# A change to a kernel

A Trainium2 kernel in Tile. Each change is traced through the code before it is run; then its result is given, and at the end why.

## The inputs

From the reference program:

~~~python
D_MODEL = 1024
BATCH = 1
SEQ = 512
DEPTH = 1
DEC_BATCH = 1
DEC_SEQ = 64
PAST_LEN = 512
CHUNK = 64
HEAD_DIM = 64
A_HEADS = 8
B_HEADS = 8
IDX_HEADS = 4
IDX_DIM = 64
TOPK_MAX = 256
ROPE_THETA = 500000.0
ROT_DIM = HEAD_DIM // 4
Q_BLOCK = 128
N_GROUPS = 4
EXPERTS_PER_GROUP = 8
N_EXPERTS = N_GROUPS * EXPERTS_PER_GROUP
TOP_K_EXPERTS = 2
D_EXPERT = 256
N_BRANCHES = 2
RMS_EPS = 1e-6
A_WIDTH = A_HEADS * HEAD_DIM
B_WIDTH = B_HEADS * HEAD_DIM
IN_WIDTH = 3 * A_WIDTH + IDX_HEADS * IDX_DIM + IDX_DIM + IDX_HEADS + 3 * B_WIDTH + N_BRANCHES * D_MODEL
kernel_name = 'hybrid_dsa_stickbreak_hmoe_stream_step'
_drawn_inputs = setup_inputs
def setup_inputs(seed: int = 0) -> dict:
    key = jax.random.key(seed)
    ks = jax.random.split(key, 26)
    def nrm(k, shape, scale=1.0):
        return jax.random.normal(k, shape, jnp.float32) * scale
    return {
        'x_prompt': nrm(ks[0], (BATCH, SEQ, D_MODEL)),
        'x_sample': nrm(ks[1], (DEC_BATCH, DEC_SEQ, D_MODEL)),
        'cache_a_k': nrm(ks[2], (DEPTH, DEC_BATCH, PAST_LEN, A_HEADS, HEAD_DIM)),
        'cache_a_v': nrm(ks[3], (DEPTH, DEC_BATCH, PAST_LEN, A_HEADS, HEAD_DIM)),
        'cache_a_kidx': nrm(ks[4], (DEPTH, DEC_BATCH, PAST_LEN, IDX_DIM)),
        'cache_b_k': nrm(ks[5], (DEPTH, DEC_BATCH, PAST_LEN, B_HEADS, HEAD_DIM)),
        'cache_b_v': nrm(ks[6], (DEPTH, DEC_BATCH, PAST_LEN, B_HEADS, HEAD_DIM)),
        'c_prompt': nrm(ks[7], (BATCH, D_MODEL)),
        'c_sample': nrm(ks[8], (DEC_BATCH, D_MODEL)),
        'w_ada': nrm(ks[9], (DEPTH, D_MODEL, 6 * D_MODEL), 0.5 * D_MODEL ** -0.5),
        'b_ada': nrm(ks[10], (DEPTH, 6 * D_MODEL), 0.02),
        'norm1_g': 1.0 + nrm(ks[11], (DEPTH, D_MODEL), 0.02),
        'w_in': nrm(ks[12], (DEPTH, D_MODEL, IN_WIDTH), D_MODEL ** -0.5),
        'qnorm_g': 1.0 + nrm(ks[13], (DEPTH, HEAD_DIM), 0.02),
        'knorm_g': 1.0 + nrm(ks[14], (DEPTH, HEAD_DIM), 0.02),
        'w_up_a': nrm(ks[15], (DEPTH, A_WIDTH, D_MODEL), A_WIDTH ** -0.5),
        'w_up_b': nrm(ks[16], (DEPTH, B_WIDTH, D_MODEL), B_WIDTH ** -0.5),
        'w_out': nrm(ks[17], (DEPTH, D_MODEL, D_MODEL), D_MODEL ** -0.5),
        'norm2_g': 1.0 + nrm(ks[18], (DEPTH, D_MODEL), 0.02),
        'w_rg': nrm(ks[19], (DEPTH, D_MODEL, N_GROUPS), D_MODEL ** -0.5),
        'b_rg': nrm(ks[20], (DEPTH, N_GROUPS), 0.01),
        'w_re': nrm(ks[21], (DEPTH, D_MODEL, N_EXPERTS), D_MODEL ** -0.5),
        'b_re': nrm(ks[22], (DEPTH, N_EXPERTS), 0.01),
        'w_e_gate': nrm(ks[23], (DEPTH, N_EXPERTS, D_MODEL, D_EXPERT), D_MODEL ** -0.5),
        'w_e_up': nrm(ks[24], (DEPTH, N_EXPERTS, D_MODEL, D_EXPERT), D_MODEL ** -0.5),
        'w_e_down': nrm(ks[25], (DEPTH, N_EXPERTS, D_EXPERT, D_MODEL), D_EXPERT ** -0.5),
    }
def setup_inputs(seed=0):
    import zlib
    import numpy as np
    out = dict(_drawn_inputs(seed))
    spreads = {}
    factors = {'cache_a_k': 2.903,
     'cache_a_kidx': 2.841,
     'cache_b_k': 8.0,
     'cache_b_v': 3.18,
     'norm1_g': 2.896,
     'qnorm_g': 8.0,
     'knorm_g': 2.926,
     'norm2_g': 5.411,
     'b_rg': 8.0,
     'b_re': 8.0}
    for name, (base, spread) in spreads.items():
        noise = np.random.default_rng([zlib.crc32(name.encode()), seed]).standard_normal(out[name].shape)
        drawn = base * np.exp(spread * noise) if base else spread * noise
        out[name] = jnp.asarray(drawn.astype(out[name].dtype))
    for name, factor in factors.items():
        out[name] = (out[name] * factor).astype(out[name].dtype)
    return out
~~~

## The kernel

This version passes the check below. Parts that the changes do not touch are left out, as marked.

~~~python
from contextlib import ExitStack
import numpy as np
import concourse.bass as bass
import concourse.tile as tile
from concourse import mybir
from concourse._compat import with_exitstack
F32 = mybir.dt.float32
F32R = mybir.dt.float32r
BF = mybir.dt.bfloat16
I32 = mybir.dt.int32
AF = mybir.ActivationFunctionType
ALU = mybir.AluOpType
AX = mybir.AxisListType
PSUM = bass.MemoryType.PSUM
DRAM = bass.MemoryType.DRAM
D = 1024
SEQ = 512
DEC = 64
PAST = 512
NTOK = SEQ + DEC
NT = 5
EPS = 1e-6
KD = 8
CQA, CKA, CVA, CQI, CQB, CKB, CVB, CG = 0, 512, 1024, 1536, 1860, 2372, 2884, 3396
NEG = -1.0e30
SCORE_OUT = -1.0e38
SCORE_TAKEN = -3.0e38
CAP = 64
NE = 32
FE = 256
OVROWS = 512
NSLOT = NE * CAP
MAXOV = 17
EMPTY = 4096.0
def rows(t):
    return 128 if t < 4 else 64
@with_exitstack
def body(ctx, tc, I, O):
    nc = tc.nc
    pe, dve, act, pool, sp = nc.tensor, nc.vector, nc.scalar, nc.gpsimd, nc.sync
    def open_pool(**kw):
        cm = tc.tile_pool(**kw)
        return cm, cm.__enter__()
    const = ctx.enter_context(tc.tile_pool(name="const", bufs=1))
    work = ctx.enter_context(tc.tile_pool(name="work", bufs=2))
    small = ctx.enter_context(tc.tile_pool(name="small", bufs=4))
    ps = ctx.enter_context(tc.tile_pool(name="ps", bufs=1, space=PSUM))
    dram = ctx.enter_context(tc.tile_pool(name="dram", bufs=1, space=DRAM))
    def bank(tag, bufs):
        return lambda name: ps.tile([128, 512], F32, name=name, tag=tag, bufs=bufs)
    mm_ps, s_ps, tp_ps, av_ps = bank("mm", 2), bank("s", 3), bank("tp", 2), bank("av", 1)
    ident = const.tile([128, 128], F32, name="ident")
    sp.dma_start(ident, I["c_ident"])
    csil = const.tile([16, 128], F32, name="csil")
    sp.dma_start(csil[0:8], I["c_prompt"].rearrange("o (k p) -> (o k) p", p=128))
    sp.dma_start(csil[8:16], I["c_sample"].rearrange("o (k p) -> (o k) p", p=128))
    prow = const.tile([64, 128], F32, name="prow")
# ... lines 58 to 60 left out
    mod_d = dram.tile([2, 4, 1024], F32, name="mod_d")
    ye_d = dram.tile([2 * NTOK, D], F32, name="ye_d")
    ov_d = dram.tile([128, 4], I32, name="ov_d")
    ovf_d = dram.tile([128, 1], F32, name="ovf_d")
    identb = const.tile([128, 128], BF, name="identb")
    dve.tensor_copy(identb, ident)
    pwm = const.tile([128, 8], F32, name="pwm")
    dve.memset(pwm, -0.5)
    zero1 = const.tile([128, 1], F32, name="zero1")
    dve.memset(zero1, 0.0)
    sel0 = const.tile([128, 128], BF, name="sel0")
    dve.memset(sel0, 0.0)
    dve.memset(sel0[0:64, 64:128], NEG)
    wix = const.tile([128, NT, 4], F32, name="wix")
    def evac(i, out, in_):
        if i % 2 == 0:
            act.copy(out, in_)
        else:
            dve.tensor_copy(out, in_)
    def rstd_of(ssq, n, scale, name):
        r = small.tile([128, 8], F32, name=name, tag="rstd")
        p = ssq.shape[0]
        pool.tensor_scalar(r[:p, :n], ssq, scale, EPS, op0=ALU.mult, op1=ALU.add)
        pool.tensor_tensor(r[:p, :n], r[:p, :n], pwm[:p, :n], op=ALU.pow)
        return r[:p, :n]
# ... lines 86 to 89 left out
    cl = const.tile([128, KD, 2, 16], F32, name="cl")
    dve.tensor_copy(cl, tpc[:, 0:16].rearrange("p (g k) -> p k g", g=2)[:, :, :, None].to_broadcast([128, KD, 2, 16]))
    prT = const.tile([128, 64], F32, name="prT")
    dve.tensor_copy(prT, tpc[:, 64:128])
    w8 = ctx.enter_context(tc.tile_pool(name="w8", bufs=1, side="right"))
    V_cm, Vp = open_pool(name="V", bufs=1, side="right")
    wada = I["w_ada"][0].rearrange("(k p) n -> p k n", p=128)
    def ada_step(p, c0, k, pl=None):
        w = (pl or w8).tile([128, 2048], F32, name="wa", tag="raw", bufs=4 if pl else 2)
        sp.dma_start(w, wada[:, k, c0:c0 + 2048])
        for j in range(4):
            pe.matmul(p[32 * j:32 * j + 32, :], cl[:, k].rearrange("p g r -> p (g r)"),
                      w[:, j * 512:(j + 1) * 512], start=(k == 0), stop=(k == KD - 1))
    def ada_rows(p, pl):
        m = pl.tile([128, 512], F32, name="modrow", tag="modrow", bufs=1)
        dve.tensor_copy(m, p)
        return m
    hT_cm, hTp = open_pool(name="hT", bufs=1)
    hT = hTp.tile([128, KD, 1216], F32R, name="hT")
    HP, HS, LS, LP = 0, 512, 576, 640
    x_cm, xp = open_pool(name="xp", bufs=1)
    xnT = xp.tile([128, KD, NTOK], F32, name="xnT")
    xt = {}
    def load_x(t):
        r = rows(t)
        xt[t] = xp.tile([128, D], F32, name="x", tag="x", bufs=3)
        sp.dma_start(xt[t][:r], I["x_prompt"][0, t * 128:t * 128 + r] if t < 4 else I["x_sample"][0])
    def turn_x(t):
        r = rows(t)
        x = xt[t]
        sq = xp.tile([128, D], BF, name="sq", tag="sq", bufs=1)
        ss = small.tile([128, 1], F32, name="ss", tag="ss")
# ... lines 122 to 131 left out
    mod1 = const.tile([128, 2, 2, 8], F32, name="mod1")
    s1 = const.tile([128, 2, 8], F32, name="s1")
    wa0 = {}
    def load_ada(hf, k):
        w = wa0[hf, k] = xp.tile([128, 2, 512], F32, name="wa0", tag="raw", bufs=8)
        sp.dma_start(w, wada[:, k, 0:2048].rearrange("p (v n) -> p v n", v=2)[:, :, hf * 512:(hf + 1) * 512])
    def ada_first(hf):
# ... lines 139 to 144 left out
        m = xp.tile([128, 256], F32, name="m0", tag="m0", bufs=1)
# ... lines 146 to 155 left out
    rope = const.tile([128, NT, 32], F32, name="rope")
    sp.dma_start(rope[:, 0:4, :], I["c_rope"][0:512].rearrange("(t p) c -> p t c", p=128))
    sp.dma_start(rope[0:64, 4, :], I["c_rope"][512:576])
    trib = const.tile([128, 192], BF, name="trib")
    trib_f = xp.tile([128, 192], F32, name="trib_f", tag="modrow", bufs=1)
    sp.dma_start(trib_f, I["c_causal"])
    dve.tensor_scalar(trib, trib_f, -1.0e9, None, op0=ALU.mult)
    gq = const.tile([128, 2, 64], F32, name="gq")
    sp.dma_start(gq[:, 0, :], I["qnorm_g"].to_broadcast([128, 64]))
    sp.dma_start(gq[:, 1, :], I["knorm_g"].to_broadcast([128, 64]))
    def split_weights(src, n, pool_=None, tags=("raw", "whi", "wlo"), bufs=2, slow=()):
        wp = pool_ or w8
        kk = src.shape[0] // 128
        raw = wp.tile([128, kk, n], F32, name="raw", tag=tags[0], bufs=bufs)
        sp.dma_start(raw, src.rearrange("(k p) n -> p k n", p=128))
        hi = wp.tile([128, kk, n], F32R, name="whi", tag=tags[1], bufs=bufs)
        lo = wp.tile([128, kk, n], F32R, name="wlo", tag=tags[2], bufs=bufs)
        for a in range(0, kk, 2):
            act.copy(hi[:, a:a + 2], raw[:, a:a + 2])
            (pool if a in slow else dve).tensor_tensor(lo[:, a:a + 2], raw[:, a:a + 2], hi[:, a:a + 2].bitcast(F32),
                                                       op=ALU.subtract)
        return hi, lo
    def norm_in(k):
        h = xp.tile([128, NTOK], F32, name="h", tag="h", bufs=3)
        for g, a, b in ((0, 0, 512), (1, 512, 576)):
            (pool if k % 4 in (1, 2) else dve).tensor_scalar(h[:, a:b], xnT[:, k, a:b], s1[:, g, k:k + 1],
                                                             mod1[:, g, 0, k:k + 1], op0=ALU.mult, op1=ALU.add)
        act.copy(hT[:, k, 0:576], h)
        dve.tensor_sub(hT[:, k, LP:LP + 576], h, hT[:, k, 0:576].bitcast(F32))
        act.copy(hT[:, k, LS:LS + 64], hT[:, k, LP + 512:LP + 576].bitcast(F32))
# ... lines 186 to 209 left out
    def three(p, n, lhs_hi, lhs_lo, hi, lo):
        for k in range(KD):
            a, b = lhs_hi(k), lhs_lo(k)
            pe.matmul(p[:, :n], a, hi[:, k, :], start=(k == 0), stop=False)
            pe.matmul(p[:, :n], a, lo[:, k, :], start=False, stop=False)
            pe.matmul(p[:, :n], b, hi[:, k, :], start=False, stop=(k == KD - 1))
    def stacked(p, n, lhs, hi, lo):
        for k in range(KD):
            pe.matmul(p[:, :n], lhs(k), hi[:, k, :], start=(k == 0), stop=False)
            pe.matmul(p[:, :n], lhs(k), lo[:, k, :], start=False, stop=(k == KD - 1))
        u = work.tile([64, 324], F32, name="vsum", tag="vsum")
        act.copy(u[:, :n], p[64:128, :n])
        dve.tensor_add(u[:, :n], p[0:64, :n], u[:, :n])
        return u[:, :n]
    pending = []
    def advance():
        for g in list(pending):
            if next(g, True):
                pending.remove(g)
    def flush():
        while pending:
            advance()
    def project(c0, n, handler, order=(4, 0, 1, 2, 3), w=None, banks=(mm_ps, mm_ps)):
        hi, lo = w or split_weights(w_in[:, c0:c0 + n], n)
        for _ in range(2):
# ... lines 235 to 245 left out
    def do_rope(dst, src, t, nh, eng=dve):
        r = rows(t)
        tab = rope[:r, t, None, :]
        a = work.tile([128, 8, 16], F32, name="ra", tag="ra")
        b = work.tile([128, 8, 16], F32, name="rb", tag="rb")
        eng.tensor_tensor(a[:r, :nh], src[:, :, 0:16], tab[:, :, 0:16].to_broadcast([r, nh, 16]), op=ALU.mult)
        eng.tensor_tensor(b[:r, :nh, 0:8], src[:, :, 8:16], tab[:, :, 16:24].to_broadcast([r, nh, 8]), op=ALU.mult)
        eng.tensor_tensor(b[:r, :nh, 8:16], src[:, :, 0:8], tab[:, :, 24:32].to_broadcast([r, nh, 8]), op=ALU.mult)
        eng.tensor_tensor(dst[:, :, 0:16], a[:r, :nh], b[:r, :nh], op=ALU.add)
    def out_rows(o, t, c0, n):
        if t < 4:
            return O[o + "_p"][t * 128:(t + 1) * 128, c0:c0 + n]
        return O[o + "_s"][:, c0:c0 + n]
    def to_T(src, t, c, dst):
        r = rows(t)
        tp = tp_ps("tpq")
        for j in range(2):
            pe.transpose(tp[:, j * 128:j * 128 + r], src[:r, j * 128:(j + 1) * 128], ident[:r, :r])
        evac(t, dst, tp[:, 0:256].rearrange("p (j c) -> p j c", j=2)[:, :, :r])
    def normed_handler(c, gi, out, dst_p, dst_s):
        def f(t, p):
            r = rows(t)
            if t % 2:
                y = work.tile([128, 4, 64], F32, name="yn", tag="yh", bufs=3)
            else:
                y = Wp.tile([128, 4, 64], F32, name="yn", tag="wb", bufs=3)
            src = p[:r].rearrange("p (h d) -> p h d", h=4)
            sq = work.tile([128, 4, 64], F32, name="sqh", tag="sqh")
            act.activation(sq[:r], src, AF.Square)
            dve.tensor_mul(y[:r], src, gq[:r, gi, None, :].to_broadcast([r, 4, 64]))
            ss = small.tile([128, 4], F32, name="ssh", tag="ssh")
# ... lines 277 to 290 left out
    def plain_handler(c, out, dst_p, dst_s):
        def f(t, p):
            r = rows(t)
            y = work.tile([128, 256], F32, name="yp", tag="yh", bufs=3)
            act.copy(y[:r], p[:r])
            if out:
                sp.dma_start(out_rows(out, t, c * 256, 256), y[:r])
            yield
            if t < 4:
                to_T(y, t, c, dst_p[:, 2 * c:2 * c + 2, t * 128:t * 128 + 128])
            else:
                to_T(y, t, c, dst_s[:, 2 * c:2 * c + 2, 512:576])
        return f
    def v_handler(c, out, dst):
        def f(t, p):
            r = rows(t)
            d = dst[:r, t, c * 256:(c + 1) * 256]
            act.copy(d, p[:r])
            sp.dma_start(out_rows(out, t, c * 256, 256), d)
            yield
        return f
    T_cm, Tp = open_pool(name="Tp", bufs=1)
    def v_tile(name):
        return Vp.tile([128, KD * 324], F32, name=name, tag="v", bufs=3)[:, 0:NT * 512]
    def qkv_tiles():
        return (Tp.tile([128, 4, NTOK], F32, name="qT", tag="qT"), Tp.tile([128, 4, SEQ], F32, name="kT", tag="kT"),
                Tp.tile([128, 4, PAST + DEC], F32, name="kS", tag="kS"),
                Tp.tile([128, 4, 512], F32, name="vc", tag="vc"))
    def cache_kT(src, dst):
        raw = w8.tile([128, 4, 512], F32, name="craw", tag="raw", bufs=2)
        sp.dma_start(raw, src.rearrange("o b (c p) h d -> p (o b c) (h d)", p=128))
        for pr in range(4):
            tp = tp_ps("tpc")
            for c in range(4):
                pe.transpose(tp[:, c * 128:(c + 1) * 128], raw[:, c, pr * 128:(pr + 1) * 128], ident)
            evac(pr, dst[:, pr, 0:512], tp)
    sel, acc = {0: sel0}, {}
    for t in range(1, 5):
        nk = (t + 1) * 128 if t < 4 else 576
        sel[t] = Tp.tile([128, nk], BF, name=f"sel{t}")
        acc[t] = Tp.tile([128, nk], F32, name=f"acc{t}")
    X_cm, Xp = open_pool(name="Xp", bufs=1)
    qiT = Xp.tile([128, 2, NTOK], F32, name="qiT")
    kiT = Xp.tile([128, SEQ], F32, name="kiT")
    kiS = Xp.tile([128, PAST + DEC], F32, name="kiS")
    kir = w8.tile([128, 4, 2, 64], F32, name="kir", tag="raw", bufs=2)
# ... lines 337 to 342 left out
    def qk_handler(t, p):
        r = rows(t)
        q = work.tile([128, 4, 64], F32, name="qk", tag="yh", bufs=3)
        kk = work.tile([128, 2, 64], F32, name="kk", tag="kk")
# ... lines 347 to 358 left out
        tp = tp_ps("tpi")
# ... lines 360 to 362 left out
    def scores(t):
        r = rows(t)
        nk = (t + 1) * 128 if t < 4 else 576
        for h in range(4):
            j = h % 2
            q = qiT[64 * j:64 * j + 64, h // 2, t * 128:t * 128 + r]
            rel = Xp.tile([128, 576], F32, name="rel", tag="rel", bufs=2)
# ... lines 370 to 382 left out
    def choose():
        for i in range(18):
            for t in (4, 3, 2, 1):
                if i < (16 if t < 4 else 18):
                    r = rows(t)
                    m8 = small.tile([128, 8], F32, name="m8", tag="m8")
                    dve.max(m8[:r], acc[t][:r])
                    dve.match_replace(acc[t][:r], m8[:r], acc[t][:r], SCORE_TAKEN)
        for t in (4, 3, 2, 1):
            r = rows(t)
            for j in range(1 if t < 4 else 2):
                dve.tensor_scalar(sel[t][64 * j:64 * j + r], acc[t][:r], -2.0e38, NEG, op0=ALU.is_gt, op1=ALU.mult)
# ... lines 395 to 403 left out
    def ada_filler(i, k):
        def f():
            if k == 0:
                ada_p[i] = s_ps("adas")
            ada_step(ada_p[i], 2048 * (i + 1), k)
            if k == KD - 1:
                ada_finish(i, ada_p[i])
        return f
    def ada_finish(i, p):
        m = ada_rows(p, Wp)
        br = Wp.tile([128, 512], F32, name="brow", tag="brow", bufs=1)
# ... lines 415 to 418 left out
        if i == 1:
            g2row = Wp.tile([64, 512], F32, name="g2row", tag="brow", bufs=1)
# ... lines 421 to 427 left out
    def transposed(E, nk):
        tp = tp_ps("tpe")
        n = nk // 128
        for c in range(n):
            pe.transpose(tp[:, c * 128:(c + 1) * 128], E[:, c * 128:(c + 1) * 128], ident)
        PT = Wp.tile([128, 640], F32, name="PT", tag="PT", bufs=3)
        act.copy(PT[:, :nk], tp[:, :nk])
        return PT
    def transposed_s(E):
        PT = Wp.tile([128, 640], F32, name="PT", tag="PT", bufs=3)
        tp = tp_ps("tpe")
        for c in range(4):
            pe.transpose(tp[:, c * 128:(c + 1) * 128], E[:, c * 128:(c + 1) * 128], ident)
        act.copy(PT[:, :512], tp)
        tp = tp_ps("tpe")
        pe.transpose(tp[:64, :128], E[:, 512:576], ident)
        act.copy(PT[:64, 512:640], tp[:64, :128])
        return PT
    def skewed(items, lags=(0, 2, 3)):
        for i in range(len(items) + lags[-1]):
            advance()
            for g, lag in enumerate(lags):
                if 0 <= i - lag < len(items):
                    items[i - lag][g]()
    def out_bank(t):
        return (av_ps if t % 2 else mm_ps)("o")
# ... lines 454 to 457 left out
            def scores():
                s = s_ps("sa")
                pe.matmul(s[:, :nk], qT[64 * j:64 * j + 64, c, t * 128:(t + 1) * 128],
                          kT[64 * j:64 * j + 64, c, 0:nk], start=True, stop=not probs["mask"])
                if probs["mask"]:
                    pe.matmul(s[:, nk - 128:nk], identb, trib[:, 0:128], start=False, stop=True)
                st["e", c, j] = probs["f"](t, nk, [s], 0)
            def turn():
                st["pt", c, j] = transposed(st["e", c, j], nk)
            def values():
                if (c, j) == (0, 0):
                    st["o"] = out_bank(t)
                o = st["o"]
                for kc in range(t + 1):
                    pe.matmul(o[64 * j:64 * j + 64, c * 128:(c + 1) * 128],
                              v[:, kc, (2 * c + j) * 64:(2 * c + j + 1) * 64],
                              st["pt", c, j][:, kc * 128:(kc + 1) * 128], start=(kc == 0), stop=(kc == t))
                if (c, j) == (3, 1):
                    dve.tensor_copy(oT[:, :, t * 128:(t + 1) * 128], o.rearrange("p (c q) -> p c q", c=4))
# ... lines 477 to 480 left out
        def first():
            s2 = s_ps("s2")
            for c in range(4):
                for j in range(2):
                    pe.matmul(s2[64 * j:64 * j + 64, c * 64:(c + 1) * 64], qT[64 * j:64 * j + 64, c, 512:576],
                              kS[64 * j:64 * j + 64, c, 512:576], start=True, stop=not probs["mask"])
                if probs["mask"]:
                    pe.matmul(s2[:, c * 64:(c + 1) * 64], identb, trib[:, 128:192], start=False, stop=True)
            st["pre"] = probs["pre"](s2)
        def pair(c):
            def scores():
                if c == 0:
                    first()
                s = s_ps("ss")
                for j in range(2):
                    pe.matmul(s[64 * j:64 * j + 64, :], qT[64 * j:64 * j + 64, c, 512:576],
                              kS[64 * j:64 * j + 64, c, 0:512], start=True, stop=True)
                st["e", c] = probs["f"](4, 576, [s, st["pre"]], c)
            def turn():
                st["pt", c] = transposed_s(st["e", c])
# ... lines 501 to 515 left out
    def softmax_pre(s2):
        x2 = Wp.tile([128, 2, 256], F32, name="x2", tag="pre", bufs=1)
        dve.tensor_copy(x2[:, 0], s2[:, 0:256])
        return x2
    def softmax_probs(t, nk, s, c):
        X = Wp.tile([128, 577], F32, name="X", tag="wa", bufs=3)
        mn = small.tile([128, 2], F32, name="mn", tag="mn")
# ... lines 523 to 530 left out
        sm = small.tile([128, 2], F32, name="sm", tag="sm")
# ... lines 532 to 535 left out
    def stick_pre(s2):
        kb = Wp.tile([128, 2, 256], F32, name="kbp", tag="pre", bufs=1)
        act.activation(kb[:, 0], s2[:, 0:256], AF.Sigmoid, scale=-0.125)
        act.activation(kb[:, 1], s2[:, 0:256], AF.Sigmoid, scale=0.125)
        return kb
    def stick_probs(t, nk, s, c):
        K = Wp.tile([128, 577], F32, name="K", tag="wa", bufs=3)
        B = Wp.tile([128, 576], F32, name="B", tag="wb", bufs=3)
# ... lines 544 to 556 left out
    def o_tile(name):
        return v_tile(name)[:, 0:4 * NTOK].rearrange("p (c q) -> p c q", c=4)
# ... lines 559 to 594 left out
    for nm, src in (("b", obT), ("a", oaT)):
        hl = Gp.tile([128, 2, 4, NTOK], F32R, name="o" + nm + "hl")
# ... lines 597 to 600 left out
    T8p = ctx.enter_context(tc.tile_pool(name="T8", bufs=5, side="right"))
    G1_cm, G1p = open_pool(name="G1", bufs=1, side="right")
    def bcast(pool_, v, g, tag):
        b = pool_.tile([128, D], F32, name=f"bc{v}{g}", tag=tag)
        sp.dma_start(b, mod_d[g, v:v + 1, :].to_broadcast([128, D]))
        return b
    g1 = [bcast(G1p, 0, 0, "g1p"), bcast(G1p, 0, 1, "g1s")]
    mT = [T8p.tile([128, KD, 256 if t < 4 else 128], F32R, name=f"mT{t}", tag="t8") for t in range(NT)]
    zrow = Gp.tile([128, D], F32, name="zrow")
    pool.memset(zrow, 0.0)
    zero_rows = [ye_d[128 * i:128 * i + 128] for i in range(9)]
    for pc in range(4):
        sg = {}
        for nm, g0 in (("a", 0), ("b", 1024)):
# ... lines 615 to 618 left out
            for cc in range(2):
                sgt = Gp.tile([128, NTOK], F32, name="sg", tag="sg", bufs=5)
# ... lines 621 to 655 left out
    Yp = ctx.enter_context(tc.tile_pool(name="Yp", bufs=1))
    y = Yp.tile([128, NT, D], F32, name="y")
# ... lines 658 to 660 left out
    wr = Yp.tile([128, KD, 36], F32, name="wr")
    sp.dma_start(wr[:, :, 0:4], I["w_rg"][0].rearrange("(k p) n -> p k n", p=128))
    sp.dma_start(wr[:, :, 4:36], I["w_re"][0].rearrange("(k p) n -> p k n", p=128))
    brt = Yp.tile([128, 36], F32, name="brt")
    sp.dma_start(brt[:, 0:4], I["b_rg"].to_broadcast([128, 4]))
    sp.dma_start(brt[:, 4:36], I["b_re"].to_broadcast([128, 32]))
    tri = Yp.tile([128, 128], F32, name="tri")
    sp.dma_start(tri, I["c_tri"])
    ones = Yp.tile([128, 128], F32, name="ones")
    dve.memset(ones, 1.0)
    iot = Yp.tile([128, 128], F32, name="iot")
    pool.iota(iot, pattern=[[1, 128]], base=0, channel_multiplier=0, allow_small_or_imprecise_dtypes=True)
    desc = Yp.tile([128, 32], F32, name="desc")
    dve.tensor_scalar(desc, iot[:, 0:32], -1.0, 32.0, op0=ALU.mult, op1=ALU.add)
    iot64 = Yp.tile([128, 128], F32, name="iot64")
    pool.iota(iot64, pattern=[[0, 2], [1, 64]], base=0, channel_multiplier=0, allow_small_or_imprecise_dtypes=True)
    val = Yp.tile([128, 2, NT, 2], F32, name="val")
# ... lines 678 to 681 left out
    slotf = Yp.tile([128, NT, 2], F32, name="slotf")
    lgg = Yp.tile([128, NT, 4], F32, name="lgg")
    lge = Yp.tile([128, NT, 32], F32, name="lge")
    dve.memset(lgg[64:128, 0], 0.0)
    dve.memset(lge[64:128, 0], 0.0)
    g2 = Yp.tile([128, 2, 512], F32, name="g2")
    E1 = ctx.enter_context(tc.tile_pool(name="E1", bufs=2))
    Z_cm, Zp = open_pool(name="Zp", bufs=1)
    a2s, sh2s = bcast(Zp, 2, 1, "A2"), bcast(Zp, 1, 1, "sh2")
    modr = Zp.tile([32, 128], F32, name="modr")
# ... lines 692 to 698 left out
    modc = Zp.tile([128, 2, 2, KD], F32, name="modc")
    dve.tensor_copy(modc, tpm2[:, 0:32].rearrange("p (g v k) -> p g v k", g=2, v=2))
    wrs = Zp.tile([128, 2, KD, 36], F32, name="wrs")
    cst = Zp.tile([128, 2, 36], F32, name="cst")
    shb = Zp.tile([128, KD, 128], F32, name="shb", tag="h2", bufs=2)
# ... lines 704 to 711 left out
    order = (4, 0, 1, 2, 3)
    pos = {t: i for i, t in enumerate(order)}
    def out_part(t, pc, w):
# ... lines 715 to 717 left out
        cs = slice(pc * 256, (pc + 1) * 256)
        tm = work.tile([128, 256], F32, name="tm", tag="yh", bufs=3)
# ... lines 720 to 726 left out
    def route(t, a2, sh2):
# ... lines 728 to 730 left out
        for half in range(2):
# ... lines 732 to 735 left out
            yT = Zp.tile([128, 4, 128], F32, name="yT", tag="yT", bufs=2)
# ... lines 737 to 740 left out
        h = Zp.tile([128, D], F32, name="h2", tag="h2", bufs=2)
        ss = small.tile([128, 1], F32, name="ss2", tag="ss")
# ... lines 743 to 746 left out
        def finish():
            h2[t] = T8p.tile([128, 2 if t < 4 else 1, D], F32R, name="h2hl", tag="t8")
# ... lines 749 to 762 left out
    R = Yp.tile([128, 8, NT], F32, name="R")
    q = Yp.tile([128, 5, NT, 32], F32, name="rq")
    q4 = Yp.tile([128, 2, NT, 4], F32, name="rq4")
    M = Yp.tile([128, NT, 32], F32, name="M")
    top = Yp.tile([128, NT, 2], F32, name="top")
    rank = Yp.tile([128, NT, 2], F32, name="rank")
    ov = Yp.tile([128, 2, NT, 2], F32, name="ov")
    def choose_slots(a, b):
        n = b - a
        def over(x, m):
            return x[:, :, None].to_broadcast([128, n, m])
# ... lines 774 to 795 left out
        for p in range(a):
            pe.matmul(rk[:, 0:32 * n], ones, M[:, p, None, :].to_broadcast([128, n, 32]), start=(p == 0), stop=False)
        pe.matmul(rk[:, 0:32 * n], tri, M[:, a:b].rearrange("p t e -> p (t e)"), start=(a == 0), stop=(n == 1))
        for p in range(a, b - 1):
            pe.matmul(rk[:, 32 * (p + 1 - a):32 * n], ones, M[:, p, None, :].to_broadcast([128, b - p - 1, 32]),
                      start=False, stop=(p == b - 2))
        rkv = rk[:, 0:32 * n].rearrange("p (t e) -> p t e", t=n)
        for i in range(2):
            dve.tensor_mul(q[:, i, a:b], rkv, q[:, 3 + i, a:b])
            dve.reduce_sum(rank[:, a:b, i], q[:, i, a:b], axis=AX.X)
        dve.tensor_scalar(ov[:, 0, a:b], top[:, a:b], -float(OVROWS - CAP),
                          float(NSLOT - CAP + 32 * (OVROWS - CAP)), op0=ALU.mult, op1=ALU.add)
        dve.scalar_tensor_tensor(ov[:, 1, a:b], rank[:, a:b], float(CAP), ov[:, 0, a:b], op0=ALU.is_ge, op1=ALU.mult)
        dve.scalar_tensor_tensor(ov[:, 0, a:b], top[:, a:b], -float(CAP), rank[:, a:b], op0=ALU.mult, op1=ALU.add)
        dve.scalar_tensor_tensor(slotf[:, a:b], ov[:, 0, a:b], 32.0 * CAP, ov[:, 1, a:b], op0=ALU.add, op1=ALU.add)
        if a == 0:
            dve.tensor_copy(slotf[64:128, 0], slotf[0:64, 0])
    def choice_weights():
        ds = q4[:, 1]
        dve.tensor_sub(ds, lgg, R[:, 0, :, None].to_broadcast([128, NT, 4]))
        act.activation(ds, ds, AF.Exp)
        dve.reduce_sum(R[:, 4], ds, axis=AX.X)
        dve.tensor_sub(R[:, 5], R[:, 3], R[:, 2])
        act.activation(R[:, 6], R[:, 5], AF.Exp)
        dve.scalar_tensor_tensor(R[:, 7], R[:, 6], 1.0, R[:, 4], op0=ALU.add, op1=ALU.mult)
        dve.reciprocal(val[:, 1, :, 0], R[:, 7])
        dve.tensor_mul(val[:, 1, :, 1], val[:, 1, :, 0], R[:, 6])
    def one_hot(base, n, a, b, keep):
        if a == 0:
            keep["adj"] = small.tile([128, NT, 2], F32, name="adj", tag="adj", bufs=2)
            keep["oh"] = Yp.tile([128, NT, 128], F32R, name="ohg", tag="ohg", bufs=2)
        adj, oh = keep["adj"], keep["oh"]
        dve.tensor_scalar(adj[:, a:b], slotf[:, a:b], base, None, op0=ALU.subtract)
        for t in range(a, b):
            dve.tensor_scalar(oh[:, t, :n], iot[:, :n], adj[:, t, 0:1], None, op0=ALU.is_equal)
            dve.scalar_tensor_tensor(oh[:, t, :n], iot[:, :n], adj[:, t, 1:2], oh[:, t, :n].bitcast(F32),
                                     op0=ALU.is_equal, op1=ALU.add)
    def slot_table():
        tb = s_ps("tb")
        first = True
        for t in range(NT):
            for i in range(2):
                r = rows(order[t])
                hot = small.tile([128, 128], F32, name="hot", tag="hot", bufs=2)
                rhs = small.tile([128, 2, 32], F32, name="rhs", tag="rhs", bufs=2)
# ... lines 841 to 843 left out
                pe.matmul(tb[:, 0:64], hot[:r], rhs[:r].rearrange("p v e -> p (v e)"),
                          start=first, stop=(t == NT - 1 and i == 1))
                first = False
        dve.tensor_scalar(rowc[:, 0], tb[:, 0:32], EMPTY, None, op0=ALU.add)
        dve.tensor_copy(rowc[:, 1], tb[:, 32:64])
        row_indices(rowc[:, 0], rowc[:, 1], NE, sidx, wslot)
    wg_ = I["w_e_gate"][0].rearrange("e (p k) f -> e p k f", k=KD)
    wu_ = I["w_e_up"][0].rearrange("e (p k) f -> e p k f", k=KD)
    wd_ = I["w_e_down"][0].rearrange("e (p k) d -> e p k d", k=2)
    def load_expert(e, i):
        out = []
        for nm, src, k, n in (("g", wg_, KD, FE), ("u", wu_, KD, FE), ("d", wd_, 2, D)):
            if i % 3 == 0:
                w = E1.tile([128, k, n], F32, name="we" + nm, tag="w" + nm, bufs=1)
            else:
                w = w8.tile([128, k, n], F32, name="we" + nm, tag={"g": "raw", "u": "whi", "d": "wlo"}[nm], bufs=2)
            out.append((w, src[e].rearrange("e p k f -> (e p) k f") if len(src[e].shape) == 4 else src[e], k // 2))
        for a in range(2):
            for w, src, k in out[0:2]:
                sp.dma_start(w[:, a * k:a * k + k], src[:, a * k:a * k + k])
        sp.dma_start(out[2][0], out[2][1])
        return [w for w, _, _ in out]
    for pc in range(2):
        for t in order:
            out_part(t, pc, wo[pc])
    wo = [split_weights(w_out[:, pc * 256:(pc + 1) * 256], 256) for pc in (2, 3)]
    for t in order:
        for pc in (2, 3):
            out_part(t, pc, wo[pc - 2])
# ... lines 873 to 878 left out
        if t == 4:
            route(t, a2s, sh2s)
            late.pop(0)()
            a2p, sh2p = bcast(Zp, 2, 0, "A2"), bcast(Zp, 1, 0, "sh2")
            ahead = {e: load_expert(e, e) for e in range(3)}
        else:
            route(t, a2p, sh2p)
# ... lines 886 to 891 left out
    pcol = Yp.tile([128, 4], F32, name="pcol")
    pool.iota(pcol[:, 0:1], pattern=[[0, 1]], base=0, channel_multiplier=1, allow_small_or_imprecise_dtypes=True)
    half = Yp.tile([128, 1], F32, name="half")
    dve.tensor_scalar(half, pcol[:, 0:1], 64.0, None, op0=ALU.is_ge)
    ovrow = Yp.tile([1, 128, 4], I32, name="ovrow")
    def overflow_blocks():
# ... lines 898 to 900 left out
        ovt = Yp.tile([128, 5, 32], F32, name="ovt")
        cnt, nb, cum = ovt[:, 0], ovt[:, 1], ovt[:, 2]
        dve.tensor_copy(cnt, pc_[:, 0:32])
        dve.tensor_scalar(nb, cnt, float(CAP), None, op0=ALU.is_gt)
        for b in range(2, 9):
            dve.scalar_tensor_tensor(nb, cnt, float(CAP * b), nb, op0=ALU.is_gt, op1=ALU.add)
        dve.tensor_tensor_scan(cum, nb, zero1.to_broadcast([128, 32]), initial=0.0, op0=ALU.add, op1=ALU.add)
        dve.tensor_scalar(ovt[:, 3], cum, pcol[:, 0:1], 0.0, op0=ALU.is_le, op1=ALU.add, accum_out=pcol[:, 1:2])
        dve.scalar_tensor_tensor(ovt[:, 4], cum, pcol[:, 0:1], nb, op0=ALU.is_le, op1=ALU.mult, accum_out=pcol[:, 2:3])
        dve.tensor_sub(pcol[:, 3:4], pcol[:, 0:1], pcol[:, 2:3])
        ovi = Yp.tile([128, 4], I32, name="ovi")
        ovf = Yp.tile([128, 2], F32, name="ovf")
        dve.tensor_copy(ovi[:, 0:1], pcol[:, 1:2])
        dve.scalar_tensor_tensor(ovf[:, 0:1], pcol[:, 1:2], float(OVROWS // CAP), pcol[:, 3:4], op0=ALU.mult, op1=ALU.add)
        dve.memset(ovi[:, 1:2], 0)
        dve.tensor_copy(ovi[:, 2:3], cum[:, 31:32])
        dve.memset(ovi[:, 3:4], 0)
        dve.tensor_scalar(ovf[:, 1:2], ovf[:, 0:1], float(CAP), float(NSLOT), op0=ALU.mult, op1=ALU.add)
        act.dma_start(ov_d, ovi)
        act.dma_start(ovf_d, ovf[:, 1:2])
        act.dma_start(ovrow, ov_d.rearrange("(o a) b -> o a b", o=1))
    def row_indices(row, wt, n, sct, wps):
        f = Yp.tile([128, 4, 32], F32, name="ixf", tag="ixf")
        dve.tensor_scalar(f[:, 0, :n], row, 2.0, half, op0=ALU.mult, op1=ALU.add)
        dve.tensor_copy(sct, f[:, 0, :n])
        dve.tensor_scalar(f[:, 1, :n], row, float(SEQ), None, op0=ALU.is_ge)
        dve.tensor_scalar(f[:, 2, :n], row, float(NTOK), None, op0=ALU.is_ge)
        dve.scalar_tensor_tensor(f[:, 3, :n], row, float(NTOK + SEQ), f[:, 1, :n], op0=ALU.is_ge, op1=ALU.add)
        dve.tensor_sub(f[:, 1, :n], f[:, 3, :n], f[:, 2, :n])
        dve.tensor_mul(wps[:, 1, :n], wt, f[:, 1, :n])
        dve.tensor_sub(wps[:, 0, :n], wt, wps[:, 1, :n])
    sidx = Yp.tile([128, NE], I32, name="sidx")
    wslot = Yp.tile([128, 2, NE], F32, name="wslot")
    rowc = Yp.tile([128, 2, NE], F32, name="rowc")
    Z_cm.__exit__(None, None, None)
    G1_cm.__exit__(None, None, None)
    Ep = ctx.enter_context(tc.tile_pool(name="Ep", bufs=2))
    def gathered_T(base, n, oh=None):
        if oh is None:
            oh = {}
            one_hot(base, n, 0, NT, oh)
        oh = oh["oh"]
        xg = Ep.tile([128, D], F32, name="xg", tag="xg")
        for hf in range(2):
            p = mm_ps("pxg")
            for t in order:
                for i in range(2 if t < 4 else 1):
                    pe.matmul(p[:n, :], oh[:, pos[t], :n], h2[t][:, i, hf * 512:(hf + 1) * 512],
                              start=(t == 4), stop=(t == 3 and i == 1))
            act.copy(xg[:n, hf * 512:(hf + 1) * 512], p[:n, :])
        xT = Ep.tile([128, KD, 128], F32, name="xT", tag="xT")
        xv = xg.rearrange("s (p k) -> s k p", k=KD)
        for hf in range(2):
            tp = tp_ps("tpg")
            for kk in range(4):
                pe.transpose(tp[:, kk * 128:kk * 128 + n], xv[:n, hf * 4 + kk, :], ident[:n, :n])
            evac(1, xT[:, hf * 4:hf * 4 + 4, :n], tp.rearrange("p (k c) -> p k c", k=4)[:, :, :n])
        return xT
    def expert(xT, c0, w, wp, ws):
        gu = s_ps("gu")
        for k in range(KD):
            for j in range(2):
                pe.matmul(gu[64 * j:64 * j + 64, 0:FE], xT[:, k, c0:c0 + CAP], w[j][:, k, :],
                          start=(k == 0), stop=(k == KD - 1))
        sl = Ep.tile([128, FE], F32, name="sl", tag="sl")
        act.activation(sl[64:128], gu[0:64, 0:FE], AF.Silu)
        dve.tensor_mul(sl[64:128], sl[64:128], gu[64:128, 0:FE])
        av = sl.rearrange("s (p k) -> s k p", k=2)
        ta = av_ps("ta")
        for k in range(2):
            pe.transpose(ta[:, k * 64:(k + 1) * 64], av[64:128, k, :], ident[64:128, 64:128])
        aT = Ep.tile([128, 2, CAP], F32, name="aT", tag="aT")
        act.copy(aT, ta[:, 0:128].rearrange("p (k c) -> p k c", k=2))
        dn = s_ps("dn")
        for k in range(2):
            for j in range(2):
                pe.matmul(dn[64 * j:64 * j + 64, :], aT[:, k, :], w[2][:, k, j * 512:(j + 1) * 512],
                          start=(k == 0), stop=(k == 1))
        ye = Ep.tile([128, 2, 512], F32, name="ye", tag="ye")
        dve.scalar_tensor_tensor(ye[:, 0], dn, wp, g2[:, 0], op0=ALU.mult, op1=ALU.mult)
        dve.scalar_tensor_tensor(ye[:, 1], dn, ws, g2[:, 1], op0=ALU.mult, op1=ALU.mult)
        dve.tensor_add(ye[:, 0], ye[:, 0], ye[:, 1])
        return ye[:, 0]
    ye_rows = ye_d.rearrange("r (j c) -> (r j) c", j=2)
    puts = []
    def put_rows(ye, idx_ap):
        st = pool.indirect_dma_start(out=ye_rows, out_offset=bass.IndirectOffsetOnAxis(ap=idx_ap, axis=0),
                                     in_=ye, in_offset=None, bounds_check=4 * NTOK - 1, oob_is_err=False)
        for o in puts:
            tc.declare_no_dep(st.ins, o.ins, reason="every slot holds a row of its own")
        puts.append(st)
    for pr_ in range(NE // 2 - 1):
        xT = gathered_T(128.0 * pr_, 128, hots if pr_ == 0 else None)
        if pr_ == 0:
            slot_table()
        if pr_ == 2:
            overflow_blocks()
        for e2 in range(2):
            e = 2 * pr_ + e2
            w = ahead.pop(e) if e in ahead else load_expert(e, e)
            put_rows(expert(xT, 64 * e2, w, wslot[:, 0, e:e + 1], wslot[:, 1, e:e + 1]), sidx[:, e:e + 1])
    last = (NE - 2, NE - 1)
    wl = {e: load_expert(e, e) for e in last}
    xT_last = gathered_T(64.0 * last[0], 128)
    ohT = Ep.tile([128, 2, NT, 128], F32R, name="ohT", bufs=1)
    for e in last:
        adj = small.tile([128, NT, 2], F32, name="adj", tag="adj", bufs=2)
        dve.tensor_scalar(adj, slotf, float(CAP * e), None, op0=ALU.subtract)
        for t in range(NT):
            r = rows(order[t])
            hot = small.tile([128, 128], F32, name="hot", tag="hot", bufs=2)
            dve.tensor_scalar(hot[:r], iot64[:r], adj[:r, t, 0:1], None, op0=ALU.is_equal)
            dve.scalar_tensor_tensor(hot[:r], iot64[:r], adj[:r, t, 1:2], hot[:r], op0=ALU.is_equal, op1=ALU.add)
            tp = tp_ps("tpo")
            pe.transpose(tp[:, 0:r], hot[:r], ident[:r, :r])
            act.copy(ohT[:, e - last[0], t, 0:r], tp[:, 0:r])
    nov = nc.values_load(ovrow[0:1, 0, 2:3], min_val=0, max_val=MAXOV,
                         skip_runtime_bounds_check_because="at most 1152 routed rows in blocks of 64")
    with tc.For_i(0, nov, 1) as it:
        ent = nc.values_load(ovrow[0:1, bass.ds(it, 1), 0:1].rearrange("o a b -> o (a b)"), min_val=0, max_val=NE - 1,
                             engines=[mybir.EngineType.SP],
                             skip_runtime_bounds_check_because="counts experts whose blocks come before")
        base = Yp.tile([128, 1], F32, name="base")
        sp.dma_start(base, ovf_d[bass.ds(it, 1), :].to_broadcast([128, 1]))
        adj = small.tile([128, NT, 2], F32, name="adj", tag="adj", bufs=2)
        dve.tensor_scalar(adj, slotf, base, None, op0=ALU.subtract)
        tb = s_ps("tbo")
        for t in range(NT):
            for i in range(2):
                r = rows(order[t])
                hot = small.tile([128, 128], F32, name="hot", tag="hot", bufs=2)
                dve.tensor_scalar(hot[:r], iot64[:r], adj[:r, t, i:i + 1], None, op0=ALU.is_equal)
                pe.matmul(tb[:, 0:2], hot[:r], val[:r, :, t, i], start=(t == 0 and i == 0), stop=(t == NT - 1 and i == 1))
        idf = Yp.tile([128, 2], F32, name="idf")
        dve.tensor_scalar(idf[:, 0:1], tb[:, 0:1], EMPTY, None, op0=ALU.add)
        dve.tensor_copy(idf[:, 1:2], tb[:, 1:2])
        idi = Yp.tile([128, 1], I32, name="idi")
        wsl = Yp.tile([128, 2, 1], F32, name="wsl")
        row_indices(idf[:, 0:1], idf[:, 1:2], 1, idi, wsl)
        xT = gathered_T(base, 64)
        ye = expert(xT, 0, load_expert(bass.ds(ent, 1), 2), wsl[:, 0], wsl[:, 1])
        pool.indirect_dma_start(out=ye_rows, out_offset=bass.IndirectOffsetOnAxis(ap=idi[:, 0:1], axis=0),
                                in_=ye, in_offset=None, bounds_check=4 * NTOK - 1, oob_is_err=False)
    z = {}
    for t in order:
        r = rows(t)
        z[t] = T8p.tile([128, 2, D], F32, name="z", tag="t8")
        sp.dma_start(z[t][:r], ye_d.rearrange("(i q) d -> q i d", i=2)[t * 128:t * 128 + r])
    for i, e in enumerate(last):
        ye = expert(xT_last, 64 * i, wl[e], wslot[:, 0, e:e + 1], wslot[:, 1, e:e + 1])
        yhl = Ep.tile([128, 2, 512], F32R, name="yhl", tag="yhl", bufs=1)
        act.copy(yhl[:, 0], ye)
        dve.tensor_sub(yhl[:, 1], ye, yhl[:, 0].bitcast(F32))
        for t in order:
            r = rows(t)
            for j in range(2):
                p = mm_ps("pys")
                js = slice(64 * j, 64 * j + 64)
                for k in range(2):
                    pe.matmul(p[:r], ohT[js, i, pos[t], 0:r], yhl[js, k], start=(k == 0), stop=(k == 1))
                cs = slice(512 * j, 512 * j + 512)
                dve.tensor_add(y[:r, t, cs], y[:r, t, cs], p[:r])
    for t in order:
        r = rows(t)
        pool.tensor_tensor(z[t][:r, 0], z[t][:r, 0], z[t][:r, 1], op=ALU.add)
        dve.tensor_add(y[:r, t], y[:r, t], z[t][:r, 0])
        if t < 4:
            act.dma_start(O["y_p"][t * 128:(t + 1) * 128, :], y[:, t])
        else:
            act.dma_start(O["y_s"], y[:64, t])
_INS = ['x_prompt', 'x_sample', 'cache_a_k', 'cache_a_v', 'cache_a_kidx', 'cache_b_k', 'cache_b_v', 'c_prompt',
        'c_sample', 'w_ada', 'b_ada', 'norm1_g', 'w_in', 'qnorm_g', 'knorm_g', 'w_up_a', 'w_up_b', 'w_out',
        'norm2_g', 'w_rg', 'b_rg', 'w_re', 'b_re', 'w_e_gate', 'w_e_up', 'w_e_down']
_OUTS = [('y_p', (1, 512, 1024)), ('y_s', (1, 64, 1024)),
# ... lines 1075 to 1078 left out
_FLAT = {'y_p': "o t d -> (o t) d", 'y_s': "o t d -> (o t) d", 'aki_p': "l b t d -> (l b t) d",
         'aki_s': "l b t d -> (l b t) d"}
def _constants():
    pos = np.concatenate([np.arange(512), 512 + np.arange(64)]).astype(np.float32)
    freqs = (np.float32(500000.0) ** (-np.arange(0, 16, 2, dtype=np.float32) / np.float32(16))).astype(np.float32)
    ang = pos[:, None] * freqs[None, :]
    cos, sin = np.cos(ang).astype(np.float32), np.sin(ang).astype(np.float32)
    r = np.arange(128)
    causal = np.zeros((128, 192), np.float32)
    causal[:, 0:128] = (r[None, :] >= r[:, None])
    causal[:, 128:192] = (np.arange(64)[None, :] >= (r % 64)[:, None])
    return {'c_rope': np.concatenate([cos, cos, -sin, sin], axis=1),
            'c_ident': np.eye(128, dtype=np.float32),
            'c_causal': causal,
            'c_tri': (r[:, None] < r[None, :]).astype(np.float32)}
def kernel(**inputs):
    import concourse.bacc as bacc
    from concourse.bass_utils import run_bass_kernel_spmd
    nc = bacc.Bacc("TRN2", target_bir_lowering=False, num_devices=1)
    arrays, I, O = {}, {}, {}
    feeds = {n: np.ascontiguousarray(inputs[n]) for n in _INS}
    feeds.update(_constants())
    for n, a in feeds.items():
        arrays["in_" + n] = a
        I[n] = nc.dram_tensor("in_" + n, a.shape, mybir.dt.from_np(a.dtype), kind="ExternalInput").ap()
    for n, shape in _OUTS:
        ap = nc.dram_tensor("out_" + n, shape, F32, kind="ExternalOutput").ap()
        O[n] = ap.rearrange(_FLAT.get(n, "l b t h d -> (l b t) (h d)"))
    with tile.TileContext(nc) as tc:
        body(tc, I, O)
# ... lines 1109 to 1111 left out
~~~

## The check

Each version is built for the chip and then run in the instruction-level simulator with its race detector on. The run must end, and the outputs must be finite and agree with the reference within bounds. A version can fail by a data race, a semaphore race, a deadlock, NaN or inf, wrong values, a read of memory that it has not written, or a refusal by the build. The simulator fills memory that was never written with NaN and refuses most reads of bytes that still belong to an earlier tile. Tile gives a tile its slot at its first write; tiles of one tag take their slots in the order in which the code first writes them, while other ready work may be reordered; a deadlock over slots is found when the kernel is built.

## Change 1, to the kernel above

~~~diff
--- before.py
+++ after.py
@@ -940,7 +940,7 @@
             oh = {}
             one_hot(base, n, 0, NT, oh)
         oh = oh["oh"]
-        xg = Ep.tile([128, D], F32, name="xg", tag="xg")
+        xg = Ep.tile([128, D], F32, name="xg", tag="xg", bufs=1)
         for hf in range(2):
             p = mm_ps("pxg")
             for t in order:
@@ -999,13 +999,9 @@
             e = 2 * pr_ + e2
             w = ahead.pop(e) if e in ahead else load_expert(e, e)
             put_rows(expert(xT, 64 * e2, w, wslot[:, 0, e:e + 1], wslot[:, 1, e:e + 1]), sidx[:, e:e + 1])
-    last = (NE - 2, NE - 1)
-    wl = {e: load_expert(e, e) for e in last}
-    xT_last = gathered_T(64.0 * last[0], 128)
-    ohT = Ep.tile([128, 2, NT, 128], F32R, name="ohT", bufs=1)
-    for e in last:
+    def turned(base, ohT):
         adj = small.tile([128, NT, 2], F32, name="adj", tag="adj", bufs=2)
-        dve.tensor_scalar(adj, slotf, float(CAP * e), None, op0=ALU.subtract)
+        dve.tensor_scalar(adj, slotf, base, None, op0=ALU.subtract)
         for t in range(NT):
             r = rows(order[t])
             hot = small.tile([128, 128], F32, name="hot", tag="hot", bufs=2)
@@ -1013,7 +1009,44 @@
             dve.scalar_tensor_tensor(hot[:r], iot64[:r], adj[:r, t, 1:2], hot[:r], op0=ALU.is_equal, op1=ALU.add)
             tp = tp_ps("tpo")
             pe.transpose(tp[:, 0:r], hot[:r], ident[:r, :r])
-            act.copy(ohT[:, e - last[0], t, 0:r], tp[:, 0:r])
+            act.copy(ohT[:, t, 0:r], tp[:, 0:r])
+    def add_rows(ye, ohT):
+        yhl = Ep.tile([128, 2, 512], F32R, name="yhl", tag="yhl", bufs=1)
+        act.copy(yhl[:, 0], ye)
+        dve.tensor_sub(yhl[:, 1], ye, yhl[:, 0].bitcast(F32))
+        for t in order:
+            r = rows(t)
+            for j in range(2):
+                p = mm_ps("pys")
+                js = slice(64 * j, 64 * j + 64)
+                for k in range(2):
+                    pe.matmul(p[:r], ohT[js, pos[t], 0:r], yhl[js, k], start=(k == 0), stop=(k == 1))
+                cs = slice(512 * j, 512 * j + 512)
+                dve.tensor_add(y[:r, t, cs], y[:r, t, cs], p[:r])
+    def store_y():
+        for t in order:
+            if t < 4:
+                act.dma_start(O["y_p"][t * 128:(t + 1) * 128, :], y[:, t])
+            else:
+                act.dma_start(O["y_s"], y[:64, t])
+    last = (NE - 2, NE - 1)
+    wl = {e: load_expert(e, e) for e in last}
+    xT_last = gathered_T(64.0 * last[0], 128)
+    ohT = Ep.tile([128, 2, NT, 128], F32R, name="ohT", tag="ohT", bufs=1)
+    for i, e in enumerate(last):
+        turned(float(CAP * e), ohT[:, i])
+    z = {}
+    for t in order:
+        r = rows(t)
+        z[t] = T8p.tile([128, 2, D], F32, name="z", tag="t8")
+        sp.dma_start(z[t][:r], ye_d.rearrange("(i q) d -> q i d", i=2)[t * 128:t * 128 + r])
+    for i, e in enumerate(last):
+        add_rows(expert(xT_last, 64 * i, wl[e], wslot[:, 0, e:e + 1], wslot[:, 1, e:e + 1]), ohT[:, i])
+    for t in order:
+        r = rows(t)
+        pool.tensor_tensor(z[t][:r, 0], z[t][:r, 0], z[t][:r, 1], op=ALU.add)
+        dve.tensor_add(y[:r, t], y[:r, t], z[t][:r, 0])
+    store_y()
     nov = nc.values_load(ovrow[0:1, 0, 2:3], min_val=0, max_val=MAXOV,
                          skip_runtime_bounds_check_because="at most 1152 routed rows in blocks of 64")
     with tc.For_i(0, nov, 1) as it:
@@ -1038,36 +1071,10 @@
         wsl = Yp.tile([128, 2, 1], F32, name="wsl")
         row_indices(idf[:, 0:1], idf[:, 1:2], 1, idi, wsl)
         xT = gathered_T(base, 64)
-        ye = expert(xT, 0, load_expert(bass.ds(ent, 1), 2), wsl[:, 0], wsl[:, 1])
-        pool.indirect_dma_start(out=ye_rows, out_offset=bass.IndirectOffsetOnAxis(ap=idi[:, 0:1], axis=0),
-                                in_=ye, in_offset=None, bounds_check=4 * NTOK - 1, oob_is_err=False)
-    z = {}
-    for t in order:
-        r = rows(t)
-        z[t] = T8p.tile([128, 2, D], F32, name="z", tag="t8")
-        sp.dma_start(z[t][:r], ye_d.rearrange("(i q) d -> q i d", i=2)[t * 128:t * 128 + r])
-    for i, e in enumerate(last):
-        ye = expert(xT_last, 64 * i, wl[e], wslot[:, 0, e:e + 1], wslot[:, 1, e:e + 1])
-        yhl = Ep.tile([128, 2, 512], F32R, name="yhl", tag="yhl", bufs=1)
-        act.copy(yhl[:, 0], ye)
-        dve.tensor_sub(yhl[:, 1], ye, yhl[:, 0].bitcast(F32))
-        for t in order:
-            r = rows(t)
-            for j in range(2):
-                p = mm_ps("pys")
-                js = slice(64 * j, 64 * j + 64)
-                for k in range(2):
-                    pe.matmul(p[:r], ohT[js, i, pos[t], 0:r], yhl[js, k], start=(k == 0), stop=(k == 1))
-                cs = slice(512 * j, 512 * j + 512)
-                dve.tensor_add(y[:r, t, cs], y[:r, t, cs], p[:r])
-    for t in order:
-        r = rows(t)
-        pool.tensor_tensor(z[t][:r, 0], z[t][:r, 0], z[t][:r, 1], op=ALU.add)
-        dve.tensor_add(y[:r, t], y[:r, t], z[t][:r, 0])
-        if t < 4:
-            act.dma_start(O["y_p"][t * 128:(t + 1) * 128, :], y[:, t])
-        else:
-            act.dma_start(O["y_s"], y[:64, t])
+        ohT = Ep.tile([128, NT, 128], F32R, name="ohTo", tag="ohT", bufs=1)
+        turned(base, ohT)
+        add_rows(expert(xT, 0, load_expert(bass.ds(ent, 1), 2), wsl[:, 0], wsl[:, 1]), ohT)
+        store_y()
 _INS = ['x_prompt', 'x_sample', 'cache_a_k', 'cache_a_v', 'cache_a_kidx', 'cache_b_k', 'cache_b_v', 'c_prompt',
         'c_sample', 'w_ada', 'b_ada', 'norm1_g', 'w_in', 'qnorm_g', 'knorm_g', 'w_up_a', 'w_up_b', 'w_out',
         'norm2_g', 'w_rg', 'b_rg', 'w_re', 'b_re', 'w_e_gate', 'w_e_up', 'w_e_down']
~~~

### Trace

1. The diff, hunk by hunk.
 - `xg` in `gathered_T` goes from the pool's two slots to `bufs=1` (Ep, tag `xg`).
 - The one-hot transposes move into `turned(base, ohT)`, touching `adj`, `hot`, PSUM tag `tp` and `ohT`.
 - The add of expert rows into `y` moves into `add_rows`: `yhl`, PSUM tag `mm`, `y`.
 - The stores move into `store_y` on the ACT queue.
 - The loads of `z` (T8p, tag `t8`), the last two experts, the `z` add and a first `store_y()` now stand before `nov` and `For_i`.
 - In the loop, the scatter through `idi` is replaced by `turned`, `add_rows` and `store_y`, with a new `ohTo` tile on tag `ohT`.

2. `xg` with one slot. Each call writes `xg[:n, 0:512]` and `xg[:n, 512:1024]`, and eight transposes read it into `xT`. The next call's first `act.copy` into `xg` waits for those transposes. They need `ident` and the `tp` banks, whose evacuations go to `xT` on DVE. Does anything among them need the next `xg`? No: `xT` has two slots, and an earlier `xT` is released by the gate and up matmuls of `expert`, which come earlier in the code. It costs overlap only.

3. Space in Ep. `xg` is 1024 × 4 = 4096 bytes per slot, so one slot is given back. `ohT` is 2 × 5 × 128 × 4 = 5120 bytes with one slot as before. `ohTo` is 2560 bytes and shares that tag, whose slot is sized to the larger tile. `yhl` keeps its 4096 bytes. The pool shrinks by 4 KiB, so there is no space refusal here.

4. Operands of `turned`. Before the loop `base` is a float. In the loop it is the F32 tile `base` [128, 1], used as a per-partition scalar exactly as in the loop's own `dve.tensor_scalar(adj, slotf, base, ...)`. It is filled by `sp.dma_start(base, ovf_d[...])` before that use. `hot[:r]` is [r, 128]; the transpose gives `tp[:, 0:r]`; `act.copy(ohT[:, t, 0:r], ...)` fits both `ohT[:, i]` (shape [128, 5, 128]) and `ohTo`. For t = 0 the token tile is 4, r = 64; for t = 4 it is tile 3, r = 128. The F32R write is a rounded copy of 0 and 1. Legal.

5. Values of `add_rows`. `iot64` repeats 0..63 twice along the free axis, so rows 0:64 and 64:128 of `ohT` both hold the slot map. `ye` has output columns 0:512 on partitions 0:64 and 512:1024 on 64:128, matching `js`. The stationary operand `ohT[js, pos[t], 0:r]` and the moving `yhl[js, k]` start on the same partition, 0 or 64. The output is [r, 512], one bank, with `start` at k = 0 and `stop` at k = 1. In the loop an unfilled slot has a zero column of `hot`, hence zero weight and no contribution. Adding to `y` directly gives the sum that the scatter and `z` gave before. The arithmetic holds.

6. Zero overflow blocks. With `nov` = 0 the loop body does not run, and `store_y()` before it has stored all of `y`. With `nov` > 0 each trip stores again after its adds; these are repeated writes of the same output rows, and Tile tracks the DRAM writes and the reads of `y`. Values are not in danger from this.

7. Now the moved `z`. `T8p` is opened with `bufs=5`. Its users under tag `t8`, in code order, are:
 - `mT = [T8p.tile(..., tag="t8") for t in range(NT)]`, five tiles;
 - `h2[t] = T8p.tile([128, 2 if t < 4 else 1, D], F32R, name="h2hl", tag="t8")`, five tiles, one per routed t;
 - `z[t] = T8p.tile([128, 2, D], F32, name="z", tag="t8")`, five tiles.
 Each `h2` tile takes over a slot from an `mT` tile. After routing, the five `h2` tiles hold all five slots. Part of `finish` and `route` is left out, but the allocation line with its tag is printed.

8. When does an `h2` slot come free? `gathered_T` reads it: `pe.matmul(p[:n, :], oh[:, pos[t], :n], h2[t][:, i, hf * 512:(hf + 1) * 512], ...)`. The calls are: 15 for the pairs, one for `xT_last`, and `xT = gathered_T(base, 64)` inside `For_i`. The last is still there after the change, and it reads all five: t = 4 with one half, t = 0..3 with two. A tile's release depends on all its accessors, so each `h2` is released only after the loop.

9. Before the change, was that met? The loop came first, then `z`. All reads of `h2` preceded the first `z` write in the code, so a slot came free for each `z`. The five-slot count was enough.

10. After the change, the first trip through `for t in order` issues `sp.dma_start(z[4][:64], ...)`, the first write of `z[4]`. It needs a `t8` slot. Occupied: `h2[4]`, `h2[0]`, `h2[1]`, `h2[2]`, `h2[3]`, five of five. None can be released, since every one has a reader in the loop that stands later. The middle trip (t = 1) and the last (t = 3) are in the same position: five `z` tiles ask and no slot is free.

11. Could the loop be scheduled ahead of the `z` loads to break this? In the loop `add_rows` does `dve.tensor_add(y[:r, t, cs], y[:r, t, cs], p[:r])`. Before the loop `dve.tensor_add(y[:r, t], y[:r, t], z[t][:r, 0])` writes the same `y` rows, and `store_y()` reads them. So the loop depends on the add of `z`, the add depends on the `z` load, the load waits for an `h2` release, and the release waits for the loop. That is a closed cycle by data, whichever order the independent work takes. `bufs` of tag `t8` is untouched by the diff, and no other pool serves `z`.

12. Could it instead show as a read of another tile's data? That would need `z` to be placed over a live `h2`. Tile gives the slot at the first write only from free slots, so the write is never placed, and the cycle is found at build time before any simulated access.

13. Remaining places, briefly. The loop's `load_expert(bass.ds(ent, 1), 2)` takes `w8` slots (2 % 3 is not 0), while `wl` holds experts 30 (E1, since 30 % 3 = 0) and 31 (`w8`). Both are now used before the loop, so that release is easier than before. `ohTo` reuses the slot of `ohT`, whose readers also stand before the loop. Those close.

14. Weighing. The arithmetic, operands and space hold. The slot cycle on tag `t8` is certain on every schedule and comes before any run. The forecast is a deadlock reported when the kernel is built: `z` needs the slots of `h2`, which the overflow loop still reads.

Verdict before the run: it deadlocks (chance of passing: 3 in 100).

### Result

The version deadlocked.

~~~text
DeadlockException: Deadlock detected!
Tile z_9662 (needed by I-9663, InstDMACopy from kernel.py::1042) is waiting for a slot of tag 't8' of pool 'T8' (bufs=5); all of that tag's slots are held by h2hl_6825, h2hl_7006, h2hl_7135, h2hl_7263, h2hl_7350.
If the tiles on a line above must be live at the same time, raise bufs= for their tag or give some of them another tag.
  line 1114, in kernel: with tile.TileContext(nc) as tc:
~~~

## Trying a fix

Steps 8, 10 and 11 found it: `z_9662` is `z[4]`, asking tag `t8` of `T8` (`bufs=5`); the five `h2hl` tiles are `h2`, read again in the loop. Moving `z` ahead of `For_i` set it off. `z` needs slots free of `h2`: `w8`'s `raw` has them.

~~~diff
--- before.py
+++ after.py
@@ -1036,15 +1036,12 @@
     for i, e in enumerate(last):
         turned(float(CAP * e), ohT[:, i])
-    z = {}
-    for t in order:
-        r = rows(t)
-        z[t] = T8p.tile([128, 2, D], F32, name="z", tag="t8")
-        sp.dma_start(z[t][:r], ye_d.rearrange("(i q) d -> q i d", i=2)[t * 128:t * 128 + r])
     for i, e in enumerate(last):
         add_rows(expert(xT_last, 64 * i, wl[e], wslot[:, 0, e:e + 1], wslot[:, 1, e:e + 1]), ohT[:, i])
     for t in order:
         r = rows(t)
-        pool.tensor_tensor(z[t][:r, 0], z[t][:r, 0], z[t][:r, 1], op=ALU.add)
-        dve.tensor_add(y[:r, t], y[:r, t], z[t][:r, 0])
+        z = w8.tile([128, 2, D], F32, name="z", tag="raw", bufs=2)
+        sp.dma_start(z[:r], ye_d.rearrange("(i q) d -> q i d", i=2)[t * 128:t * 128 + r])
+        pool.tensor_tensor(z[:r, 0], z[:r, 0], z[:r, 1], op=ALU.add)
+        dve.tensor_add(y[:r, t], y[:r, t], z[:r, 0])
     store_y()
     nov = nc.values_load(ovrow[0:1, 0, 2:3], min_val=0, max_val=MAXOV,
~~~

`z` takes 8192 bytes, no more than `wa` already needs on `raw`, so no pool grows. Each `z` follows the gate weights of experts 29 and 31 or an earlier `z`, all last read before the loop. The loop's gate load then waits only for `z` adds. The remaining risk is a second fault the build hid, perhaps in the loop's repeated stores or the shared `ohT` slot; passing looks likely. Chance of passing: 85 in 100.

The patched version passed the check.

The run confirms that `z` builds and computes rightly on tag `raw` with two slots; nothing was run on a chip. The patch cures the fault and keeps the whole change, though no run tested its hunks alone. It gives up overlap: the third `z` load must wait for the first `z` tile's adds, which follow the last experts' adds to the same `y` rows. No other printed place needs mending.

## Why change 1 failed

The rule comes from the message and the code: a tile gets a slot only when one of its tag is free, and a slot is freed only after its tile's last use. Before the change the loop stood ahead of the `z` loads, so the reads of `h2` were over when `z` asked. After it, the loop had to wait for the `z` adds to `y`, and the `z` loads for the loop's reads of `h2`.

On a chip. The build stops while the instructions are being ordered, so no program exists and nothing reaches a chip.

The trace in hindsight. The real cause was reached; steps 8, 10 and 11 decided it and hold. The counts hold: 32 // 2 - 1 = 15 pair calls, five slots, 4096 bytes per `xg` slot, 5120 for `ohT`, 2560 for `ohTo`. The result settles the question of step 12: the build stopped, so no misplaced read arose. Step 7 leaned on `route` and `finish`, partly left out, but the tag line is printed and the message bears it out. The remaining places of step 13 showed no second fault, and the patched version, which keeps them, passed in the simulator.

To carry over. When a block that allocates tiles is moved ahead of a loop, list the current holders of its tag and their last uses. If the loop still uses so many of them that too few slots are left for the tiles that the block holds at once, and the loop also depends on the moved block, the missing slots can never come free.
